# A change to a kernel

A Trainium2 kernel in raw Bass. Each change is traced through the code before it is run; then its result is given, and at the end why.

## The inputs

From the reference program:

~~~python
D_MODEL = 1024
BATCH = 1
SEQ = 256
DEPTH = 2
GLA_HEADS = 4
GLA_VW = D_MODEL // 2
GLA_DV = GLA_VW // GLA_HEADS
GLA_KW = GLA_VW // 2
GLA_DK = GLA_KW // GLA_HEADS
GLA_LORA = 16
GLA_TAU = 16.0
GLA_CHUNK = 64
RWKV_W = D_MODEL - GLA_VW
RWKV_HEAD = 64
RWKV_HEADS = RWKV_W // RWKV_HEAD
RWKV_W_LORA = 32
RWKV_A_LORA = 32
RWKV_G_LORA = 96
RWKV_LNX_EPS = 64e-5
ATT_HEADS = 8
ATT_HEAD = D_MODEL // ATT_HEADS
IDX_HEADS = 8
IDX_DIM = 64
TOPK_MAX = 256
Q_BLOCK = 128
ROPE_THETA = 10000.0
NEG = -1e30
PEER_HEADS = 8
PEER_DKEY = 128
PEER_NKEYS = 128
PEER_N_EXPERTS = PEER_NKEYS * PEER_NKEYS
PEER_TOPK = 16
PEER_TOKEN_BLOCK = 128
DN_ALPHA = (2 * DEPTH) ** 0.25
DN_BETA = (8 * DEPTH) ** -0.25
LN_EPS = 1e-5
N_EVEN = (DEPTH + 1) // 2
N_ODD = DEPTH // 2
GLA_SPLITS = (GLA_KW, GLA_KW, GLA_VW, GLA_VW, GLA_LORA)
RWKV_SPLITS = (RWKV_W, RWKV_W, RWKV_W, RWKV_W_LORA, RWKV_A_LORA, RWKV_G_LORA)
GLA_IN = sum(GLA_SPLITS)
RWKV_IN = sum(RWKV_SPLITS)
F32 = jnp.float32
def setup_inputs(seed=0):
    out = dict(first_inputs(seed))
    for name, value in second_inputs(seed + 1).items():
        if name != "x":
            out[name + "_2"] = value
    return out
def setup_inputs(seed=0):
    import zlib
    import numpy as np
    out = dict(_drawn_inputs(seed))
    spreads = {}
    factors = {'gla_a_b': 3.246,
     'rwkv_w2': 8.0,
     'rwkv_lnx_b': 2.705,
     'norm_mix_g_2': 3.392,
     'conv_b_2': 11.827,
     'conv_ln_g_2': 18.013,
     'conv_ln_b_2': 16.28,
     'hgrn_onorm_g_2': 8.0,
     'norm_xa_g_2': 8.0,
     'norm_mem_g_2': 7.655,
     'router_group_b_2': 64.0,
     'router_expert_b_2': 43.904,
     'final_norm_g_2': 7.858,
     'norm_ffn_g_2': 8.0,
     'router_group_w_2': 3.857,
     'router_expert_w_2': 3.713,
     'moe_w_gate_2': 3.492,
     'moe_w_up_2': 3.306,
     'moe_w_down_2': 3.3}
    for name, (base, spread) in spreads.items():
        noise = np.random.default_rng([zlib.crc32(name.encode()), seed]).standard_normal(out[name].shape)
        drawn = base * np.exp(spread * noise) if base else spread * noise
        out[name] = jnp.asarray(drawn.astype(out[name].dtype))
    for name, factor in factors.items():
        out[name] = (out[name] * factor).astype(out[name].dtype)
    return out
~~~

## The kernel

This version passes the check below. Parts that the changes do not touch are left out, as marked.

~~~python
from contextlib import ExitStack
import numpy as np
import concourse.bass as bass
from concourse import mybir
ALU = mybir.AluOpType
ACT = mybir.ActivationFunctionType
AXX = mybir.AxisListType.X
F32 = mybir.dt.float32
U32 = mybir.dt.uint32
I32 = mybir.dt.int32
F32R = mybir.dt.float32r
P = 128
T = 256
TT = T // P
# ... lines 15 to 30 left out
SLOT = 4096
NSLOT = 4
JC = 2
# ... lines 34 to 70 left out
FIX = ["gqk", "gsm", "gv", "gg", "rr", "rk", "rv", "eo0", "eo1", "pq00", "pq01",
# ... lines 72 to 75 left out
SEQ = {}
# ... lines 77 to 111 left out
def two_blocks(nc, x, mem, consts, cols, rows, small, subk, wfix, peer, moe, gtab, ctab, kvtab, out):
    ring_at = -(-nc.sbuf_base // 32) * 32
    ring = nc.alloc_sbuf_tensor("ring", [P, NSLOT, SLOT], F32)
# ... lines 115 to 128 left out
    arena = nc.alloc_sbuf_tensor("arena", [P, 23800], F32)
    rounded = nc.alloc_sbuf_tensor_at("rounded", [P, 23800], F32R, offset=arena_at)
    ps = nc.alloc_psum_tensor("ps", [P, 8, 512], F32)
    htab = nc.dram_tensor("hidden_table", (P, NKEYS * T), F32).ap()
    ytab = nc.dram_tensor("expert_rows", ((NEXP + 3) * P, D), F32).ap()
    def A(off, *shape):
        n = 1
        for d in shape:
            n *= d
        v = arena[:, off:off + n]
        if len(shape) == 2:
            return v.rearrange("p (a b) -> p a b", a=shape[0])
        if len(shape) == 3:
            return v.rearrange("p (a b c) -> p a b c", a=shape[0], b=shape[1])
        return v
# ... lines 144 to 156 left out
    def bank(b, *shape):
        v = ps[:, b, :]
        n = 1
        for d in shape:
            n *= d
        v = v[:, 0:n] if shape else v
        if len(shape) == 2:
            return v.rearrange("p (a b) -> p a b", a=shape[0])
        if len(shape) == 3:
            return v.rearrange("p (a b c) -> p a b c", a=shape[0], b=shape[1])
        return v
    def over(ap, axis, n):
        v = ap.unsqueeze(axis)
        s = list(v.shape)
        s[axis] = n
        return v.to_broadcast(s)
    def along(ap, n):
        return over(ap, len(ap.shape), n)
    ident = K("ident")
    sems = {}
    def S(name):
        if name not in sems:
            sems[name] = nc.alloc_semaphore(name)
        return sems[name]
# ... lines 181 to 193 left out
    at_seq = {n: name for name, n in SEQ.items() if name in FIX}
# ... lines 195 to 214 left out
        for tt in range(TT):
# ... lines 216 to 220 left out
    def take_transposed(dve, dst, use, gain=None):
        for tt in range(TT):
            for q in range(2):
                g = 2 * tt + q
                dve.wait_ge(S("rows_turned"), ROWS_T[use] + g + 1)
                if gain is None:
                    dve.tensor_copy(dst[:, 4 * q:4 * q + 4, tt * P:(tt + 1) * P], bank(g, 4, P)).then_inc(S("rows_taken"), 1)
# ... lines 228 to 236 left out
    def pe_tokens(pe, w, c0, n, lhs, tt, b, kd=KD):
# ... lines 238 to 243 left out
    def layer_norm_rows(dve, key, n_parts, src, width, eps, tmp):
# ... lines 245 to 251 left out
        for i in range(n_parts):
            link(dve.tensor_scalar(src(i), src(i), tmp[:, i, 12:13], tmp[:, i, 15:16], ALU.subtract, ALU.mult))
# ... lines 254 to 256 left out
    def dve_rms(dve, key, src, width, rs, tmp, dst):
        link(dve.tensor_tensor(tmp, src, src, ALU.mult))
# ... lines 259 to 262 left out
        return dve.tensor_tensor(dst, src, along(rs, width), ALU.mult)
# ... lines 264 to 267 left out
    rt, at, bt, kt, bh, kh = (A(o, 4, T) for o in (8192, 9216, 10240, 12048, 13072, 14096))
# ... lines 269 to 276 left out
    ko_tok = A(20496, TT, T)
    AT = A(21008, 2, 4, P)
    Sg = A(22032, 3, 4, P)
    dec = A(23568, 2, 4)
    ms = A(23576, 8)
# ... lines 282 to 290 stand in the diff
    Uu, Yy = A(16144, TT, 512), A(17168, TT, 512)
    Spad = A(18192, 4, 8, 64)
    T1 = A(20240, 4, 64)
    ysq = A(20496, TT, 512)
    bonus = A(23600, 16)
# ... lines 296 to 321 left out
    def even_tensor(pe):
# ... lines 323 to 326 left out
        mm, ev = S("ein_mm"), S("ein_ev")
# ... lines 328 to 364 left out
        for tt in range(TT):
# ... lines 366 to 387 left out
        for tt in range(TT):
# ... lines 389 to 402 left out
        mm, ev = S("rw_mm"), S("rw_ev")
        pe.wait_ge(S("ein_ev"), 14)
        pe.wait_ge(S("even_scalar"), EVEN_ACT["rw_small"])
        for n, (w, src, kp) in enumerate((("w2", 0, 32), ("a2", 1, 32))):
            for i in range(4):
                last = pe.matmul(ps[:, 2 * n + i // 2, (i % 2) * T:(i % 2 + 1) * T], sw(w, kp)[:, i * P:(i + 1) * P],
                                 rsm[0:kp, src, 0:T], start=True, stop=True)
            last.then_inc(mm, 1)
        pe.wait_ge(S("even_vector"), EVEN_DVE["gla_state"])
        for tt in range(TT):
# ... lines 413 to 416 left out
        for tt in range(TT):
# ... lines 418 to 422 left out
        for i in range(4):
            for tt in range(TT):
                o = (i % 2) * T + tt * P
                last = pe.matmul(ps[:, i // 2, o:o + P], kinv[:, 8 * tt + 2 * i:8 * tt + 2 * i + 2, :].rearrange("p h e -> p (h e)"),
                                 ident,
                                 start=True, stop=True)
        last.then_inc(mm, 1)
        pe.wait_ge(S("even_vector"), EVEN_DVE["rw_rk"])
        for tt in range(TT):
            for i in range(4):
                o = 8 * tt + 2 * i
# ... lines 434 to 521 stand in the diff
                pe.wait_ge(ev, 2 * c)
                for h in range(8):
                    last = pe.matmul(ps[q, 0, 64 * h:64 * h + 64], AhT[:, h // 2, 64 * c:64 * c + 64],
                                     Spad[:, c, h, :], start=True, stop=True)
                last.then_inc(mm, 1)
            if c < NC64 - 1:
                pe.wait_ge(ev, 2 * c + 1)
                for i in range(4):
                    last = pe.matmul(ps[:, 1, i * P:(i + 1) * P], bhtok[q, tt, i * P:(i + 1) * P],
# ... lines 531 to 533 left out
        for tt in range(TT):
            for h in range(8):
                i, p = h // 2, h % 2
                pe.matmul(ps[:, 4 + tt, 64 * h:64 * h + 64], BR[:, i, (2 * p + tt) * P:(2 * p + tt + 1) * P],
                          Uu[:, tt, 64 * h:64 * h + 64], start=True, stop=False, skip_group_check=True)
                for c in range(2 * tt, 2 * tt + 2):
                    if c > 0:
                        q = 64 * (c % 2)
                        last = pe.matmul(ps[q:q + 64, 4 + tt, 64 * h:64 * h + 64], rt[:, i, 64 * c:64 * c + 64],
# ... lines 543 to 553 left out
    def even_scalar(act):
        mm, ev = S("ein_mm"), S("ein_ev")
        act.wait_ge(mm, 1)
        act.copy(gqT, bank(0, 2, T)).then_inc(ev, 1)
        act.wait_ge(mm, 2)
        act.copy(gkT, bank(1, 2, T)).then_inc(ev, 1)
# ... lines 560 to 562 left out
        act.copy(rsm[0:32, 0, 1:T + 1], ps[0:32, 2, T:2 * T]).then_inc(ev, 1)
        act.wait_ge(mm, 4)
        act.copy(rsm[0:32, 1, 1:T + 1], ps[0:32, 3, 0:T])
        act.copy(rsm[0:96, 2, 1:T + 1], ps[0:96, 3, T:2 * T]).then_inc(ev, 1)
# ... lines 567 to 572 left out
        for g in range(4, 6):
            act.wait_ge(mm, g + 1)
            act.copy(gv[:, g - 4, :], bank(g % 4)).then_inc(ev, 1)
# ... lines 576 to 583 left out
        for g in range(8, 14):
            act.wait_ge(mm, g + 1)
            n, h = (g - 8) // 2, g % 2
            act.copy(raw[n][:, 2 * h:2 * h + 2, 1:T + 1], bank(g % 4, 2, T)).then_inc(ev, 1)
# ... lines 588 to 590 left out
        act.wait_ge(S("rw_mm"), 1)
# ... lines 592 to 595 left out
        act.wait_ge(S("rw_mm"), 2)
# ... lines 597 to 599 left out
        act.wait_ge(S("rw_mm"), 3)
        for tt in range(TT):
            last = act.copy(g_sb[:, tt, :], bank(4 + 2 * tt))
        last.then_inc(S("even_scalar"), 1)
        act.wait_ge(S("rw_mm"), 4)
        act.activation(ps[:, 0, 0:16], ps[:, 0, 0:16], ACT.Sqrt).then_inc(S("even_scalar"), 1)
        act.wait_ge(S("even_vector"), EVEN_DVE["rw_L"])
        act.activation(rt, L_, ACT.Exp)
        act.activation(at, at, ACT.Exp)
        act.activation(bt, L_, ACT.Exp, scale=-1.0)
        act.activation(bh, bh, ACT.Exp)
# ... lines 611 to 644 stand in the diff
        std_on_scalar(act, "ln0", lnst[:, :, 14:15])
    def even_vector(dve):
        take_transposed(dve, xT, "xt0")
        dve.wait_ge(S("gz_mm"), 1)
        dve.wait_ge(S("small_in"), 48)
        for i in range(2):
# ... lines 651 to 655 left out
        for i in range(2):
            for c in range(NC64):
                q = slice(c * C64, (c + 1) * C64)
# ... lines 659 to 668 left out
        mm, ev = S("gla_mm"), S("gla_ev")
# ... lines 670 to 672 left out
        for h2 in range(2):
            dve.wait_ge(mm, 2 + h2)
            dve.copy_predicated(AT[:, h2], over(K("incl64").bitcast(U32), 1, 4), bank(6 + h2, 4, P)).then_inc(ev, 1)
        def mix(n):
            name, dst = (("mu_r", r_), ("mu_k", k_), ("mu_v", v_))[n]
# ... lines 678 to 706 left out
        for tt in range(TT):
# ... lines 708 to 738 left out
        dve.wait_ge(S("rw_mm"), 5)
# ... lines 740 to 745 left out
        dve.tensor_tensor(rt, rt, r_, ALU.mult)
        dve.scalar_tensor_tensor(at, kk_, -1.0, at, ALU.mult, ALU.mult)
        link(dve.tensor_tensor(kt, k_, bt, ALU.mult))
        dve.tensor_tensor(bt, a_, bt, ALU.mult)
        link(dve.tensor_tensor(kh, k_, bh, ALU.mult))
        link(dve.tensor_tensor(bh, a_, bh, ALU.mult))
        dve.wait_ge(S("rw_mm"), 6)
# ... lines 753 to 758 left out
        link(dve.reciprocal(ms, ms))
        o8 = o_gla.rearrange("p a (h e) -> p (a h) e", e=P)
        link(dve.tensor_tensor(o8, o8, along(ms, P), ALU.mult))
        link(dve.tensor_tensor(o8, o8, over(rowS[:, 0:P], 1, 8), ALU.mult))
        dve.wait_ge(S("ein_ev"), 8)
        link(dve.tensor_tensor(cat[:, :, 0:512], o_gla, gg, ALU.mult))
# ... lines 765 to 820 stand in the diff
            q, tt = slice(64 * (c % 2), 64 * (c % 2) + 64), c // 2
            if c == 0:
                dve.tensor_copy(Uu[q, 0, :], TNV[q, 0, :]).then_inc(ev, 1)
            else:
                n_mm += 1
                dve.wait_ge(mm, n_mm)
                dve.tensor_tensor(Uu[q, tt, :], ps[q, 0, :], TNV[q, tt, :], ALU.add).then_inc(ev, 1)
            if c < NC64 - 1:
                kv = KV[:, :, 64 * c:64 * c + 64]
                if c > 0:
                    for p in range(2):
                        s = slice(64 * p, 64 * p + 64)
# ... lines 833 to 838 left out
                for p in range(2):
                    s = slice(64 * p, 64 * p + 64)
# ... lines 841 to 844 left out
        for tt in range(TT):
            dve.wait_ge(mm, n_mm + 1 + tt)
            last = dve.tensor_tensor(Yy[:, tt, :], bank(4 + tt), Yv[:, tt, :], ALU.add)
# ... lines 848 to 904 left out
        for tt in range(TT):
# ... lines 906 to 924 left out
        for tt in range(TT):
# ... lines 926 to 931 left out
    def take_memory_group(act, g):
        b = 5 if g == 7 else 4 + g % 4
        act.wait_ge(S("memory_mm"), 4 + g + 1)
        if g < 4:
            dst = kv_out[:, 512 * g:512 * g + 512]
        else:
            dst = kv_out.rearrange("p (a d) -> p a d", a=TT)[:, g % 2, 512 * (g // 2 - 2):512 * (g // 2 - 1)]
        if g == 4:
            act.wait_ge(S("kv_stored"), 16)
        act.copy(dst, bank(b)).then_inc(S("memory_ev"), 1)
# ... lines 942 to 946 left out
        for tt in range(TT):
# ... lines 948 to 953 left out
        for tt in range(TT):
# ... lines 955 to 961 left out
    SHARE = TG // 8
    BLOCK = JG // JC
    NB = 4
    EXP_AT, SLOTS_AT, GATES_FROM, GATES_TO = 23, 30, 32, 60
    MEMORY_AT = 20
    def groups_at(c):
        first, many = GATES_FROM, GATES_TO - GATES_FROM
# ... lines 969 to 975 left out
        pe.matmul(dst, lh, rh, start=start, stop=False, **kw)
        pe.matmul(dst, lh, rl_, start=False, stop=False, **kw)
        return pe.matmul(dst, ll, rh, start=False, stop=stop, **kw)
# ... lines 979 to 1003 left out
        for tt in range(TT):
# ... lines 1005 to 1066 left out
    def peer_scalar(act, l):
        hb, gb = PEER_SLOTS * l, GROUPS * l
        def round_x():
            act.wait_ge(S("rows_taken"), ROWS_T[f"xtp{l}"] + 4)
            act.copy(xT_hi, xT[:, :, :]).then_inc(S("x_hi"), 1)
        round_x()
        for g in range(4):
            act.wait_ge(S("pq_mm"), 4 * l + g + 1)
            act.copy(qTp[:, 2 * g:2 * g + 2, :], bank(4 + g, 2, T)).then_inc(S("pq_ev"), 1)
        for b in range(8):
            tt, c, h4 = b // 4, b // 2 % 2, b % 2
            act.wait_ge(S("psc_mm"), 8 * l + b + 1)
            act.copy(s_sb[:, tt, 8 * c + 4 * h4:8 * c + 4 * h4 + 4, :], bank(b, 4, P)).then_inc(S("psc_ev"), 1)
        def split_u(c, j):
# ... lines 1081 to 1085 left out
            act.copy(u_hi[m % NB], u_raw(c, j)).then_inc(S("w1_hi"), 1)
        def gelu(c):
# ... lines 1088 to 1091 left out
            at = c % BLOCK * JC
            act.activation(h_out[q % 2][:, at:at + JC, :], bank(c % 2, JC, T), ACT.Gelu).then_inc(S("h_gelu"), 1)
# ... lines 1094 to 1097 left out
        def take_gates(g):
# ... lines 1099 to 1102 left out
            u, at = g % 2, g % SHARE * 8
# ... lines 1104 to 1108 left out
        def split_v(c, j):
# ... lines 1110 to 1116 left out
            act.copy(v_hi[m % NB], v_raw(c, j)).then_inc(S("w2_hi"), 1)
        def round_coef(c):
# ... lines 1119 to 1123 left out
            at = c % BLOCK * JC
            act.copy(coef_hi[c % 2], h_in[c // BLOCK % 2][:, at:at + JC, :]).then_inc(S("coef_hi"), 1)
# ... lines 1126 to 1152 left out
    def peer_vector(dve, l):
# ... lines 1154 to 1192 left out
        for tt in range(TT):
# ... lines 1194 to 1199 left out
        for tt in range(TT):
# ... lines 1201 to 1234 left out
        def one_hots(g):
# ... lines 1236 to 1238 left out
            dve.tensor_tensor(ohJ[u], over(K("iota"), 1, 8), along(JT[:, t8], P), ALU.is_equal).then_inc(S("g_j"), 1)
# ... lines 1240 to 1249 left out
        def product(c):
# ... lines 1251 to 1253 left out
            at = c % BLOCK * JC
# ... lines 1255 to 1261 left out
        def residue_coef(c):
            at = c % BLOCK * JC
# ... lines 1264 to 1276 left out
        for tt in range(TT):
# ... lines 1278 to 1286 left out
    def load_peer(sp, l):
        hb, gb = PEER_SLOTS * l, GROUPS * l
        def load_u(c):
            if c >= 4:
                sp.wait_ge(S("w1_lo"), JC * (hb + c - 3))
            elif c % 2 == 0:
                last = before_peer[l]
                name, count = used[at_seq[last - (last - (3, 0)[c // 2]) % NSLOT]]
                sp.wait_ge(S(name), count)
            sp.dma_start(half_slot(c % 4), peer[hb + c, :, 0:2048]).then_inc(half_full[c % 4], 16)
        def load_v(c):
            if c >= 8:
                sp.wait_ge(S("w2_lo"), JC * (hb + c - 7))
            elif c < 4:
                sp.wait_ge(S("w1_lo"), JC * (hb + PEER_SLOTS - 4 + c + 1))
            elif c < 6:
                for q in range(2):
                    sp.wait_ge(h_stored[q], 16 * (8 * l + 8))
            else:
                sp.wait_ge(S("h_mm"), JC * (hb + PEER_SLOTS))
            sp.dma_start(half_slot(c % 8), peer[hb + c, :, 2048:4096]).then_inc(half_full[c % 8], 16)
        def load_block(b):
            q = b % 2
            if b >= 2:
                sp.wait_ge(S("coef"), hb + BLOCK * (b - 1))
            else:
                for n in range(2):
                    sp.wait_ge(g_stored[n], 16 * (4 * l + 4))
            sp.wait_ge(h_stored[q], 16 * (8 * l + b // 2 + 1))
# ... lines 1316 to 1334 left out
        for tt in range(TT):
# ... lines 1336 to 1361 left out
        for tt in range(TT):
# ... lines 1363 to 1365 left out
        for n, src in enumerate((k_rot, ki_rot)):
# ... lines 1367 to 1372 left out
        for tt in range(TT):
# ... lines 1374 to 1427 left out
        for n, (dst, b, w) in enumerate(((qi_raw, 4, 512), (kv_raw, 6, 328), (q_raw[:, :, 0:512], 0, 512),
                                         (q_raw[:, :, 512:1024], 2, 512))):
# ... lines 1430 to 1433 left out
        for tt in range(TT):
# ... lines 1435 to 1451 left out
        def rotate(dst, src, n, half, cs, sn, dup=1):
# ... lines 1453 to 1463 left out
        for tt in range(TT):
# ... lines 1465 to 1476 left out
        for tt in range(TT):
# ... lines 1478 to 1501 left out
        for tt in range(TT):
# ... lines 1503 to 1571 left out
        mm, ev = S("in2_mm"), S("in2_ev")
# ... lines 1573 to 1611 left out
        for tt in range(TT):
# ... lines 1613 to 1617 left out
        for tt in range(TT):
            for h in range(4):
                last = pe.transpose(ps[:, 4 + tt, h * P:(h + 1) * P], kd[:, h, tt * P:(tt + 1) * P], ident)
        mm, ev = S("h2_mm"), S("h2_ev")
# ... lines 1622 to 1631 left out
        for tt in range(TT):
# ... lines 1633 to 1642 left out
        for tt in range(TT):
# ... lines 1644 to 1647 left out
        for tt in range(TT):
# ... lines 1649 to 1653 left out
        for tt in range(TT):
# ... lines 1655 to 1665 left out
    def mix2_scalar(act):
# ... lines 1667 to 1674 left out
        for name in IN2:
            dst, fn = dsts[name]
# ... lines 1677 to 1717 left out
    def mix2_vector(dve):
# ... lines 1719 to 1776 left out
        for tt in range(TT):
# ... lines 1778 to 1782 left out
        dve.tensor_tensor(cu, cu, over(rowS[:, 512:1024], 1, TT), ALU.add).then_inc(S("cv"), 1)
# ... lines 1784 to 1786 left out
        for tt in range(TT):
# ... lines 1788 to 1792 left out
        mm, ev = S("h2_mm"), S("h2_ev")
# ... lines 1794 to 1812 left out
        for tt in range(TT):
# ... lines 1814 to 1822 left out
        for tt in range(TT):
# ... lines 1824 to 1859 left out
        mm, ev = S("xa_mm"), S("xa_ev")
# ... lines 1861 to 1872 left out
        for tt in range(TT):
# ... lines 1874 to 1880 left out
        for tt in range(TT):
# ... lines 1882 to 1899 left out
    def xa_scalar(act):
        act.wait_ge(S("variance"), NORM["nx"])
        act.activation(rsx, rsx, ACT.Sqrt).then_inc(S("deviation"), 1)
        for g in range(4):
            act.wait_ge(S("xa_mm"), g + 1)
            act.copy(qxT[:, 2 * g:2 * g + 2, :], bank(4 + g, 2, T)).then_inc(S("xa_ev"), 1)
# ... lines 1906 to 1922 left out
        for tt in range(TT):
# ... lines 1924 to 1939 left out
    R_AT = 12288 + 16 * COLS_S
# ... lines 1941 to 1947 left out
    both = A(R_AT + 392, TT, 32)
    cnt, upto, before, over_, nth = (A(R_AT + 456 + 32 * n, 32) for n in range(5))
# ... lines 1950 to 1973 left out
    UNITS = []
# ... lines 1975 to 1983 left out
    def unit_raw(m):
        kind, b, i = UNITS[m]
# ... lines 1986 to 1994 left out
        for tt in range(TT):
# ... lines 1996 to 2057 left out
    def moe_scalar(act):
        act.wait_ge(S("variance"), NORM["nf"])
        act.activation(rsm2[:, 0, :], rsm2[:, 0, :], ACT.Sqrt).then_inc(S("deviation"), 1)
        def split_hi(m):
            kind, b, i = UNITS[m]
            if i == 0:
                act.wait_ge(*moe_full(kind, b))
            if m >= NUNIT:
                act.wait_ge(S("mo_used"), m - NUNIT + 1)
            act.copy(w_hi[m % NUNIT], unit_raw(m)).then_inc(S("mo_hi"), 1)
        def window_hi(b):
            if b > 0:
                act.wait_ge(S("mo_used"), first_done(b - 1))
            at = act.value_load(tab_i[0:1, b:b + 1], min_val=0, max_val=2 * T)
            act.copy(x_hi_b, xs_hi[:, :, bass.ds(at, WINDOW)].bitcast(F32)).then_inc(S("mo_x_hi"), 1)
        act.wait_ge(S("nf"), 1)
        act.copy(xn_hi, xn[:, :, :]).then_inc(S("xn_hi"), 1)
# ... lines 2075 to 2095 left out
        def hidden_hi(b):
# ... lines 2097 to 2099 left out
            act.copy(h_hi, bank(4)).then_inc(S("mo_h_hi"), 1)
        def take_rows(b):
# ... lines 2102 to 2104 left out
            act.copy(m_out, ps[:, 6:8, :].rearrange("p b n -> p (b n)")).then_inc(S("mo_out"), 1)
# ... lines 2106 to 2131 left out
    def moe_vector(dve):
# ... lines 2133 to 2145 left out
        def window_lo(b):
            if b > 0:
                dve.wait_ge(S("mo_used"), first_done(b - 1))
            at = dve.value_load(tab_i[0:1, b:b + 1], min_val=0, max_val=2 * T)
            dve.tensor_copy(x_lo_b, xs_lo[:, :, bass.ds(at, WINDOW)].bitcast(F32)).then_inc(S("mo_x_lo"), 1)
# ... lines 2151 to 2162 left out
        for tt in range(TT):
            last = dve.max(v8[:, tt, :], ing[:, tt, :])
        link(last)
        for tt in range(TT):
# ... lines 2167 to 2190 left out
        for tt in range(TT):
            last = dve.tensor_scalar(to_sorted[:, tt, :], iota512, pos[0][:, tt:tt + 1], None, ALU.is_equal)
        link(last)
        for tt in range(TT):
# ... lines 2195 to 2290 left out
    def load_moe(sp):
        base = SEQ["moe"]
        def load(n, of):
            s = (base + n) % NSLOT
            sp.dma_start(ring[:, s, :], of).then_inc(full[s], 16)
        def weights(kind, b):
            at = ("gate", "up", "down").index(kind)
            if b < NEXP:
                return moe[3 * b + at]
            return moe[bass.ds(spare[b - NEXP] * 3 + at, 1)].rearrange("a p s -> (a p) s")
        spare = []
        for n, (kind, b) in enumerate(CHUNKS):
            if n < NSLOT:
                name, count = used[at_seq[base + n - NSLOT]]
                sp.wait_ge(S(name), count)
            else:
                sp.wait_ge(S("mo_lo"), UNIT_NO[CHUNKS[n - NSLOT] + (3,)] + 1)
            if b == NEXP and not spare:
                sp.wait_ge(S("tables"), 1)
                spare += [sp.value_load(eq_i[0:1, q:q + 1], min_val=0, max_val=NEXP - 1) for q in range(3)]
            load(n, weights(kind, b))
# ... lines 2312 to 2314 left out
    def store(sp):
        sp.wait_ge(S("out_ready"), 1)
        sp.dma_start(out.rearrange("(a p) d -> p a d", p=P), fo).then_inc(S("stored"), 16)
        sp.wait_ge(S("stored"), 16)
    def load_fixed(sp, first, last):
        for n in range(first, last):
# ... lines 2321 to 2326 stand in the diff
            name = at_seq[n]
            s = SMALL_CHUNK.get(name, SLOT)
            sp.dma_start(ring[:, n % NSLOT, 0:s], wfix[FIX.index(name), :, 0:s]).then_inc(full[n % NSLOT], 16)
    with block_ctx as block:
        @block.sync
        def _(sp):
            load_fixed(sp, 0, after_peer[0])
            load_peer(sp, 0)
            load_fixed(sp, after_peer[0], after_peer[1])
            load_peer(sp, 1)
            load_fixed(sp, after_peer[1], SEQ["moe"])
            load_moe(sp)
            store(sp)
# ... lines 2340 to 2383 left out
def kernel(**inputs):
# ... lines 2385 to 2418 left out
    at = {"gqk": ew[:, 0:512], "gv": ew[:, 512:1024], "gg": ew[:, 1024:1536],
# ... lines 2420 to 2425 left out
        at[name] = w2[:, 512 * i:512 * i + 512]
# ... lines 2427 to 2459 left out
~~~

## The check

Each version is built for the chip and then run in the instruction-level simulator with its race detector on. The run must end, and the outputs must be finite and agree with the reference within bounds. A version can fail by a data race, a semaphore race, a deadlock, NaN or inf, wrong values, a read of memory that it has not written, or a refusal by the build. The simulator fills memory that was never written with NaN and refuses most reads of bytes that still belong to an earlier tile. The race detector takes semaphore waits and drains, with what follows from them, as order. Queue order serves between TensorE's matmuls and transposes, except in the row-tile case below; on another engine it does not order a compute instruction's write after an earlier compute instruction's read, whatever the distance. It also counts as data races, when nothing orders them, two engines on one PSUM bank and 32-partition quadrant, reads included; two matmuls from different row tiles of one tiling mode into one bank and quadrant; and two Pool instructions in which different Q7 cores both read or both write the same 16 partitions, the cores being counted from each operand's start partition. A wait on an engine's compute instruction covers its earlier compute instructions. Most reads of SBUF or PSUM bytes last written under another tensor's name are refused, padding included.

## Change 1, to the kernel above

~~~diff
--- before.py
+++ after.py
@@ -282,9 +282,28 @@
     gv = lnrow[:, 0, :].rearrange("p (a b) -> p a b", a=TT)
     gg = lnrow[:, 1, :].rearrange("p (a b) -> p a b", a=TT)
     cat = xT[:, :, :].rearrange("p k t -> p (k t)").rearrange("p (a b) -> p a b", a=TT)
-    (Wd, Md, Wo, R, W2, M2, W4, M4, M8, Td, Nt, KR) = (A(16144 + 512 * n, 2, TT, P) for n in range(12))
-    atok, khtok = A(22288, TT, P), A(22544, TT, P)
-    Xnv = A(22800, 2, TT, 64)
+    class Pair:
+        pass
+    def pair_of_heads(u):
+        v = Pair()
+        at_, flat = (arena[:, :], 16144) if u == 0 else (ring[:, 1:3, :].rearrange("p s n -> p (s n)"), 0)
+        def take(n):
+            nonlocal flat
+            flat += n
+            return at_[:, flat - n:flat]
+        (v.Wd, v.Md, v.Wo, v.R, v.W2, v.M2, v.W4, v.M4, v.M8, v.Td, v.Nt, v.KR) = (
+            take(512).rearrange("p (a b t) -> p a b t", a=2, b=TT) for n in range(12))
+        v.atok, v.khtok = (take(256).rearrange("p (a t) -> p a t", a=TT) for n in range(2))
+        v.Xnv = take(256).rearrange("p (a b e) -> p a b e", a=2, b=TT)
+        v.b = 4 * u
+        v.mm, v.ev, v.ea = (S(f"pair_{kind}{u}") for kind in ("mm", "ev", "ea"))
+        return v
+    pairs = [pair_of_heads(u) for u in range(2)]
+    PAIR_PE = {step: n + 1 for n, step in enumerate(
+        ["turned", "unit", "keys", "square", "fourth", "kr", "eighth", "r8", "rt", "off", "off2", "off3", "values", "ends"])}
+    PAIR_DVE = {step: n + 1 for n, step in enumerate(
+        ["diag", "R", "off", "keys", "M2", "R2", "KR", "R4", "R8", "Td", "W2", "R10", "R11", "Xnv", "Yv", "AhT"])}
+    PAIR_ACT = {step: n + 1 for n, step in enumerate(["turned", "W2", "M4", "M8", "W4", "M2", "KV", "TNV"])}
     BR = A(0, 4, 2 * TT * P)
     Yv, TNV, AhT, bhtok, KV = A(3072, TT, 512), A(4096, TT, 512), A(5120, 4, T), A(6144, TT, 512), A(7168, 4, 4 * 64)
     vtok = gv
@@ -434,88 +453,112 @@
                 last = pe.matmul(ps[:, 2, o:o + 2], tmp_[:, i, tt * P:(tt + 1) * P], K("ind2"), start=True, stop=True)
         last.then_inc(mm, 1)
         pe.wait_ge(S("even_vector"), EVEN_DVE["rw_tilde"])
-        ea = S("rw_ea")
         def products(b, left, right):
             for p in range(2):
                 for tt in range(TT):
                     o = (2 * p + tt) * P
                     last = pe.matmul(ps[:, b, o:o + P], left[:, p, tt, :], right[:, p, tt, :], start=True, stop=True)
             return last
-        for i in range(4):
-            e = 16 * i
-            a = 8 * i
-            if i > 0:
-                pe.wait_ge(ev, e)
-                pe.wait_ge(ea, a)
+        def turned(v, i):
+            if i > 1:
+                pe.wait_ge(v.ev, 16)
+                pe.wait_ge(v.ea, 8)
             for n, src in enumerate((at, bh, kh, v_)):
                 for tt in range(TT):
                     o = (2 * (n % 2) + tt) * P
-                    last = pe.transpose(ps[:, n // 2, o:o + P], src[:, i, tt * P:(tt + 1) * P], ident)
-            last.then_inc(mm, 1)
-            for n, (left, right) in enumerate(((bt, at), (at, bt), (kt, at), (bt, rt), (kt, rt))):
+                    last = pe.transpose(ps[:, v.b + n // 2, o:o + P], src[:, i, tt * P:(tt + 1) * P], ident)
+            last.then_inc(v.mm, 1)
+        def cross(v, i, first, pairs_):
+            for n, (left, right) in enumerate(pairs_):
                 for p in range(2):
                     q = slice(64 * p, 64 * p + 64)
                     for tt in range(TT):
-                        b, o = 2 + 2 * (n // 2) + p, (2 * (n % 2) + tt) * P
-                        last = pe.matmul(ps[:, b, o:o + P], left[q, i, tt * P:(tt + 1) * P],
-                                         right[q, i, tt * P:(tt + 1) * P], start=True, stop=True)
-            last.then_inc(mm, 1)
-            pe.wait_ge(ev, e + 1)
-            pe.wait_ge(ea, a + 1)
-            products(0, Md, Wd)
-            products(1, Wd, Md).then_inc(mm, 1)
-            pe.wait_ge(ev, e + 4)
-            pe.wait_ge(ea, a + 2)
-            products(2, M2, R)
-            products(3, M2, W2)
-            products(4, W2, M2).then_inc(mm, 1)
-            pe.wait_ge(ev, e + 5)
-            pe.wait_ge(ea, a + 3)
-            products(5, M4, R)
-            products(6, W4, M4).then_inc(mm, 1)
-            pe.wait_ge(ev, e + 6)
-            pe.wait_ge(ea, a + 4)
-            products(7, M8, R).then_inc(mm, 1)
-            pe.wait_ge(ev, e + 7)
+                        last = pe.matmul(ps[:, v.b + first + p, (2 * n + tt) * P:(2 * n + tt + 1) * P],
+                                         left[q, i, tt * P:(tt + 1) * P], right[q, i, tt * P:(tt + 1) * P],
+                                         start=True, stop=True)
+            last.then_inc(v.mm, 1)
+        def unit(v, i):
+            cross(v, i, 2, ((bt, at), (at, bt)))
+        def keys(v, i):
+            pe.wait_ge(v.ea, 8 * (i // 2) + PAIR_ACT["turned"])
+            cross(v, i, 0, ((kt, at), (bt, rt)))
+        def square(v, i):
+            pe.wait_ge(v.ev, 16 * (i // 2) + PAIR_DVE["off"])
+            products(v.b + 2, v.Md, v.Wd)
+            products(v.b + 3, v.Wd, v.Md).then_inc(v.mm, 1)
+        def fourth(v, i):
+            pe.wait_ge(v.ev, 16 * (i // 2) + PAIR_DVE["M2"])
+            pe.wait_ge(v.ea, 8 * (i // 2) + PAIR_ACT["W2"])
+            products(v.b, v.M2, v.R)
+            products(v.b + 1, v.M2, v.W2)
+            products(v.b + 2, v.W2, v.M2).then_inc(v.mm, 1)
+        def kr(v, i):
+            for p in range(2):
+                q = slice(64 * p, 64 * p + 64)
+                for tt in range(TT):
+                    last = pe.matmul(ps[:, v.b + 3, (2 * p + tt) * P:(2 * p + tt + 1) * P],
+                                     kt[q, i, tt * P:(tt + 1) * P], rt[q, i, tt * P:(tt + 1) * P], start=True, stop=True)
+            last.then_inc(v.mm, 1)
+        def eighth(v, i):
+            pe.wait_ge(v.ev, 16 * (i // 2) + PAIR_DVE["R2"])
+            pe.wait_ge(v.ea, 8 * (i // 2) + PAIR_ACT["M4"])
+            products(v.b, v.M4, v.R)
+            products(v.b + 1, v.W4, v.M4).then_inc(v.mm, 1)
+        def r8(v, i):
+            pe.wait_ge(v.ev, 16 * (i // 2) + PAIR_DVE["R4"])
+            pe.wait_ge(v.ea, 8 * (i // 2) + PAIR_ACT["M8"])
+            products(v.b + 2, v.M8, v.R).then_inc(v.mm, 1)
+        def r_turned(v, i):
+            pe.wait_ge(v.ev, 16 * (i // 2) + PAIR_DVE["R8"])
             for p in range(2):
                 for tt in range(TT):
                     o = (2 * p + tt) * P
-                    last = pe.transpose(ps[:, 0, o:o + P], R[:, p, tt, :], ident)
-            last.then_inc(mm, 1)
-            pe.wait_ge(ev, e + 8)
-            products(1, Wo, Td)
-            products(2, Td, Wo).then_inc(mm, 1)
-            pe.wait_ge(ev, e + 9)
-            pe.wait_ge(ea, a + 5)
-            products(3, W2, R)
-            products(4, W4, W2).then_inc(mm, 1)
-            pe.wait_ge(ev, e + 10)
-            pe.wait_ge(ea, a + 6)
-            products(5, M2, R).then_inc(mm, 1)
+                    last = pe.transpose(ps[:, v.b, o:o + P], v.R[:, p, tt, :], ident)
+            last.then_inc(v.mm, 1)
+        def off(v, i):
+            pe.wait_ge(v.ev, 16 * (i // 2) + PAIR_DVE["Td"])
+            products(v.b + 1, v.Wo, v.Td)
+            products(v.b + 2, v.Td, v.Wo).then_inc(v.mm, 1)
+        def off2(v, i):
+            pe.wait_ge(v.ev, 16 * (i // 2) + PAIR_DVE["W2"])
+            pe.wait_ge(v.ea, 8 * (i // 2) + PAIR_ACT["W4"])
+            products(v.b, v.W2, v.R)
+            products(v.b + 3, v.W4, v.W2).then_inc(v.mm, 1)
+        def off3(v, i):
+            pe.wait_ge(v.ev, 16 * (i // 2) + PAIR_DVE["R10"])
+            pe.wait_ge(v.ea, 8 * (i // 2) + PAIR_ACT["M2"])
+            products(v.b + 1, v.M2, v.R).then_inc(v.mm, 1)
+        def values(v, i):
             for p in range(2):
                 for tt in range(TT):
                     o = (2 * p + tt) * 64
                     vv = vtok[:, tt, i * P + 64 * p:i * P + 64 * p + 64]
-                    pe.matmul(ps[:, 6, o:o + 64], Nt[:, p, tt, :], vv, start=True, stop=True)
-                    pe.matmul(ps[:, 6, 256 + o:256 + o + 64], KR[:, p, tt, :], vv, start=True, stop=True)
+                    pe.matmul(ps[:, v.b + 2, o:o + 64], v.Nt[:, p, tt, :], vv, start=True, stop=True)
+                    pe.matmul(ps[:, v.b + 2, 256 + o:256 + o + 64], v.KR[:, p, tt, :], vv, start=True, stop=True)
             for c in range(NC64):
                 q, tt = slice(64 * (c % 2), 64 * (c % 2) + 64), c // 2
                 for p in range(2):
-                    last = pe.matmul(ps[64 * p:64 * p + 64, c % 2, 64 * tt:64 * tt + 64],
-                                     khtok[q, tt, 64 * p:64 * p + 64],
+                    last = pe.matmul(ps[64 * p:64 * p + 64, v.b + 3 * (c % 2), 64 * tt:64 * tt + 64],
+                                     v.khtok[q, tt, 64 * p:64 * p + 64],
                                      vtok[q, tt, i * P + 64 * p:i * P + 64 * p + 64], start=True, stop=True)
-            last.then_inc(mm, 1)
-            pe.wait_ge(ev, e + 13)
+            last.then_inc(v.mm, 1)
+        def ends(v, i):
+            pe.wait_ge(v.ev, 16 * (i // 2) + PAIR_DVE["Xnv"])
             for p in range(2):
                 for tt in range(TT):
                     o = (2 * p + tt) * 64
-                    pe.matmul(ps[:, 2, o:o + 64], R[:, p, tt, :], Xnv[:, p, tt, :], start=True, stop=True)
-                    last = pe.matmul(ps[64 * p:64 * p + 64, 7, tt * P:(tt + 1) * P], atok[:, tt, 64 * p:64 * p + 64],
-                                     R[:, p, tt, :], start=True, stop=True)
-            last.then_inc(mm, 1)
+                    pe.matmul(ps[:, v.b + 1, o:o + 64], v.R[:, p, tt, :], v.Xnv[:, p, tt, :], start=True, stop=True)
+                    last = pe.matmul(ps[64 * p:64 * p + 64, v.b + 1, 256 + tt * P:256 + (tt + 1) * P],
+                                     v.atok[:, tt, 64 * p:64 * p + 64], v.R[:, p, tt, :], start=True, stop=True)
+            last.then_inc(v.mm, 1)
+        for i in (0, 2):
+            for step in (turned, unit, keys, square, fourth, kr, eighth, r8, r_turned, off, off2, off3, values, ends):
+                for u in range(2):
+                    step(pairs[u], i + u)
         mm, ev = S("ch_mm"), S("ch_ev")
-        pe.wait_ge(S("rw_ev"), 64)
-        pe.wait_ge(S("rw_ea"), 32)
+        for v in pairs:
+            pe.wait_ge(v.ev, 32)
+            pe.wait_ge(v.ea, 16)
         for c in range(NC64):
             q, tt = slice(64 * (c % 2), 64 * (c % 2) + 64), c // 2
             if c > 0:
@@ -611,34 +654,46 @@
         act.activation(lamC, L_.rearrange("p i (c t) -> p i c t", t=C64)[:, :, :, C64 - 1], ACT.Exp).then_inc(S("even_scalar"), 1)
         act.wait_ge(S("variance"), NORM["gla"])
         act.activation(ms, ms, ACT.Sqrt).then_inc(S("deviation"), 1)
-        mm, ea = S("rw_mm"), S("rw_ea")
-        for i in range(4):
-            m = 7 + 12 * i
-            def take(step, *pairs):
-                act.wait_ge(mm, m + step)
-                for dst, b in pairs:
-                    last = act.copy(dst.rearrange("p a b t -> p (a b t)"), bank(b))
-                last.then_inc(ea, 1)
-            act.wait_ge(mm, m)
-            act.copy(atok, bank(0, 4, P)[:, 0:2])
-            act.copy(bhtok[:, :, i * P:(i + 1) * P], bank(0, 4, P)[:, 2:4])
-            act.copy(khtok, bank(1, 4, P)[:, 0:2])
-            act.copy(vtok[:, :, i * P:(i + 1) * P], bank(1, 4, P)[:, 2:4]).then_inc(ea, 1)
-            take(2, (W2, 0))
-            take(3, (M4, 4), (W4, 3))
-            take(4, (M8, 6))
-            take(7, (W4, 2))
-            take(8, (M2, 4))
-            act.wait_ge(mm, m + 10)
+        def take(v, i, step, *moved):
+            act.wait_ge(v.mm, 14 * (i // 2) + PAIR_PE[step])
+            for dst, b in moved:
+                last = act.copy(dst.rearrange("p a b t -> p (a b t)"), bank(v.b + b))
+            last.then_inc(v.ea, 1)
+        def turned(v, i):
+            act.wait_ge(v.mm, 14 * (i // 2) + PAIR_PE["turned"])
+            act.copy(v.atok, bank(v.b, 4, P)[:, 0:2])
+            act.copy(bhtok[:, :, i * P:(i + 1) * P], bank(v.b, 4, P)[:, 2:4])
+            act.copy(v.khtok, bank(v.b + 1, 4, P)[:, 0:2])
+            act.copy(vtok[:, :, i * P:(i + 1) * P], bank(v.b + 1, 4, P)[:, 2:4]).then_inc(v.ea, 1)
+        def take_kv(v, i):
+            act.wait_ge(v.mm, 14 * (i // 2) + PAIR_PE["values"])
             kv4 = KV[:, i, :].rearrange("p (t c e) -> p t c e", t=2, c=2)
             for c2 in range(2):
-                last = act.copy(kv4[:, :, c2, :], bank(c2, 2, 64))
-            last.then_inc(ea, 1)
-            act.wait_ge(mm, m + 11)
+                last = act.copy(kv4[:, :, c2, :], bank(v.b + 3 * c2, 2, 64))
+            last.then_inc(v.ea, 1)
+        def take_ends(v, i):
+            act.wait_ge(v.mm, 14 * (i // 2) + PAIR_PE["ends"])
             for tt in range(TT):
-                o = ps[:, 2, 0:256].rearrange("p (a b e) -> p a b e", a=2, b=TT)[:, :, tt, :]
+                o = ps[:, v.b + 1, 0:256].rearrange("p (a b e) -> p a b e", a=2, b=TT)[:, :, tt, :]
                 last = act.copy(TNV[:, tt, i * P:(i + 1) * P].rearrange("p (a e) -> p a e", a=2), o)
-            last.then_inc(ea, 1)
+            last.then_inc(v.ea, 1)
+        for i in (0, 2):
+            for u, v in enumerate(pairs):
+                turned(v, i + u)
+            for u, v in enumerate(pairs):
+                take(v, i + u, "square", (v.W2, 2))
+            for u, v in enumerate(pairs):
+                take(v, i + u, "fourth", (v.M4, 1), (v.W4, 2))
+            for u, v in enumerate(pairs):
+                take(v, i + u, "eighth", (v.M8, 1))
+            for u, v in enumerate(pairs):
+                take(v, i + u, "off", (v.W4, 2))
+            for u, v in enumerate(pairs):
+                take(v, i + u, "off2", (v.M2, 3))
+            for u, v in enumerate(pairs):
+                take_kv(v, i + u)
+            for u, v in enumerate(pairs):
+                take_ends(v, i + u)
         std = S("deviation")
         act.wait_ge(S("variance"), NORM["lnx"])
         act.activation(lst[:, 1, :], lst[:, 1, :], ACT.Sqrt).then_inc(std, 1)
@@ -765,56 +820,81 @@
         mm, ev = S("rw_mm"), S("rw_ev")
         def mask(name, n=TT):
             return over(K(name), 1, n)
-        for i in range(4):
-            m = 7 + 12 * i
-            dve.wait_ge(mm, m + 1)
-            bk = [[bank(2 + 2 * n + p, 4, P) for n in range(3)] for p in range(2)]
+        def flat(m_):
+            return m_.rearrange("p a b t -> p (a b t)")
+        def at_step(v, i, step):
+            dve.wait_ge(v.mm, 14 * (i // 2) + PAIR_PE[step])
+        def masked(v, i):
+            at_step(v, i, "unit")
             for p in range(2):
-                dve.tensor_tensor(Wd[:, p], bk[p][0][:, 0:2], mask("up16"), ALU.mult)
-                last = dve.tensor_tensor(Md[:, p], bk[p][0][:, 2:4], mask("low16"), ALU.mult)
-            last.then_inc(ev, 1)
-            dve.wait_ge(ev, 16 * i + 1)
-            R4 = R.rearrange("p a b t -> p (a b) t")
-            dve.tensor_tensor(R4, Wd.rearrange("p a b t -> p (a b) t"), over(ident, 1, 4), ALU.add).then_inc(ev, 1)
+                dve.tensor_tensor(v.Wd[:, p], bank(v.b + 2 + p, 4, P)[:, 0:2], mask("up16"), ALU.mult)
+                last = dve.tensor_tensor(v.Md[:, p], bank(v.b + 2 + p, 4, P)[:, 2:4], mask("low16"), ALU.mult)
+            last.then_inc(v.ev, 1)
+            dve.wait_ge(v.ev, 16 * (i // 2) + PAIR_DVE["diag"])
+            dve.tensor_tensor(v.R.rearrange("p a b t -> p (a b) t"), v.Wd.rearrange("p a b t -> p (a b) t"),
+                              over(ident, 1, 4), ALU.add).then_inc(v.ev, 1)
             for p in range(2):
-                dve.tensor_tensor(Wo[:, p], bk[p][0][:, 0:2], mask("upoff"), ALU.mult)
-                dve.tensor_tensor(Nt[:, p], bk[p][1][:, 0:2], mask("strict64"), ALU.mult)
-                dve.tensor_tensor(BR[:, i, 2 * p * P:(2 * p + 2) * P].rearrange("p (a b) -> p a b", a=2),
-                                  bk[p][1][:, 2:4], mask("incl64"), ALU.mult)
-                last = dve.tensor_tensor(KR[:, p], bk[p][2][:, 0:2], mask("incl64"), ALU.mult)
-            last.then_inc(ev, 1)
-            def flat(m_):
-                return m_.rearrange("p a b t -> p (a b t)")
-            dve.wait_ge(mm, m + 2)
-            dve.tensor_copy(flat(M2), bank(1)).then_inc(ev, 1)
-            dve.wait_ge(mm, m + 3)
-            dve.tensor_tensor(flat(R), flat(R), bank(2), ALU.add).then_inc(ev, 1)
-            dve.wait_ge(ev, 16 * i + 5)
-            dve.wait_ge(mm, m + 4)
-            dve.tensor_tensor(flat(R), flat(R), bank(5), ALU.add).then_inc(ev, 1)
-            dve.wait_ge(ev, 16 * i + 6)
-            dve.wait_ge(mm, m + 5)
-            dve.tensor_tensor(flat(R), flat(R), bank(7), ALU.add).then_inc(ev, 1)
-            dve.wait_ge(mm, m + 6)
-            dve.tensor_copy(flat(Td), bank(0)).then_inc(ev, 1)
-            dve.wait_ge(mm, m + 7)
-            dve.tensor_copy(flat(W2), bank(1)).then_inc(ev, 1)
-            dve.wait_ge(mm, m + 8)
-            dve.tensor_tensor(flat(R), flat(R), bank(3), ALU.add).then_inc(ev, 1)
-            dve.wait_ge(ev, 16 * i + 10)
-            dve.wait_ge(mm, m + 9)
-            dve.tensor_tensor(flat(R), flat(R), bank(5), ALU.add).then_inc(ev, 1)
-            dve.wait_ge(mm, m + 10)
-            dve.tensor_copy(Xnv, ps[:, 6, 0:256].rearrange("p (a b e) -> p a b e", a=2, b=TT)).then_inc(ev, 1)
+                last = dve.tensor_tensor(v.Wo[:, p], bank(v.b + 2 + p, 4, P)[:, 0:2], mask("upoff"), ALU.mult)
+            last.then_inc(v.ev, 1)
+        def masked_keys(v, i):
+            at_step(v, i, "keys")
+            for p in range(2):
+                dve.tensor_tensor(v.Nt[:, p], bank(v.b + p, 4, P)[:, 0:2], mask("strict64"), ALU.mult)
+                last = dve.tensor_tensor(BR[:, i, 2 * p * P:(2 * p + 2) * P].rearrange("p (a b) -> p a b", a=2),
+                                         bank(v.b + p, 4, P)[:, 2:4], mask("incl64"), ALU.mult)
+            last.then_inc(v.ev, 1)
+        def moved(v, i, step, dst, b):
+            at_step(v, i, step)
+            dve.tensor_copy(flat(dst), bank(v.b + b)).then_inc(v.ev, 1)
+        def added(v, i, step, b, before):
+            at_step(v, i, step)
+            dve.wait_ge(v.ev, 16 * (i // 2) + PAIR_DVE[before])
+            dve.tensor_tensor(flat(v.R), flat(v.R), bank(v.b + b), ALU.add).then_inc(v.ev, 1)
+        def masked_kr(v, i):
+            at_step(v, i, "kr")
+            dve.tensor_tensor(v.KR.rearrange("p a b t -> p (a b) t"), bank(v.b + 3, 4, P), mask("incl64", 4), ALU.mult)\
+               .then_inc(v.ev, 1)
+        def take_values(v, i):
+            at_step(v, i, "values")
+            dve.tensor_copy(v.Xnv, ps[:, v.b + 2, 0:256].rearrange("p (a b e) -> p a b e", a=2, b=TT)).then_inc(v.ev, 1)
             for tt in range(TT):
-                o = ps[:, 6, 256:512].rearrange("p (a b e) -> p a b e", a=2, b=TT)[:, :, tt, :]
+                o = ps[:, v.b + 2, 256:512].rearrange("p (a b e) -> p a b e", a=2, b=TT)[:, :, tt, :]
                 last = dve.tensor_copy(Yv[:, tt, i * P:(i + 1) * P].rearrange("p (a e) -> p a e", a=2), o)
-            last.then_inc(ev, 1)
-            dve.wait_ge(mm, m + 11)
-            dve.tensor_copy(AhT[:, i, :], ps[:, 7, 0:T]).then_inc(ev, 3)
+            last.then_inc(v.ev, 1)
+        def take_ends(v, i):
+            at_step(v, i, "ends")
+            dve.tensor_copy(AhT[:, i, :], ps[:, v.b + 1, 256:512]).then_inc(v.ev, 1)
+        for i in (0, 2):
+            for u, v in enumerate(pairs):
+                masked(v, i + u)
+            for u, v in enumerate(pairs):
+                masked_keys(v, i + u)
+            for u, v in enumerate(pairs):
+                moved(v, i + u, "square", v.M2, 3)
+            for u, v in enumerate(pairs):
+                added(v, i + u, "fourth", 0, "R")
+            for u, v in enumerate(pairs):
+                masked_kr(v, i + u)
+            for u, v in enumerate(pairs):
+                added(v, i + u, "eighth", 0, "R2")
+            for u, v in enumerate(pairs):
+                added(v, i + u, "r8", 2, "R4")
+            for u, v in enumerate(pairs):
+                moved(v, i + u, "rt", v.Td, 0)
+            for u, v in enumerate(pairs):
+                moved(v, i + u, "off", v.W2, 1)
+            for u, v in enumerate(pairs):
+                added(v, i + u, "off2", 0, "R8")
+            for u, v in enumerate(pairs):
+                added(v, i + u, "off3", 1, "R10")
+            for u, v in enumerate(pairs):
+                take_values(v, i + u)
+            for u, v in enumerate(pairs):
+                take_ends(v, i + u)
         mm, ev = S("ch_mm"), S("ch_ev")
-        dve.wait_ge(S("rw_ev"), 64)
-        dve.wait_ge(S("rw_ea"), 32)
+        for v in pairs:
+            dve.wait_ge(v.ev, 32)
+            dve.wait_ge(v.ea, 16)
         link(dve.memset(Spad, 0.0))
         n_mm = 0
         for c in range(NC64):
@@ -2321,6 +2401,8 @@
             peer_done = [l for l in range(2) if 0 <= n - after_peer[l] < NSLOT]
             for l in peer_done:
                 sp.wait_ge(S("w2_lo"), JC * (PEER_SLOTS * l + PEER_SLOTS - 6 + 2 * (n - after_peer[l])))
+            if at_seq[n] in ("pq00", "pq01"):
+                sp.wait_ge(pairs[1].mm, 28)
             if n >= NSLOT and not peer_done:
                 name, count = used[at_seq[n - NSLOT]]
                 sp.wait_ge(S(name), count)
~~~

### Trace

1. Hunks in order.
 - Buffers: the single scratch set (`Wd`…`KR`, `atok`, `khtok`, `Xnv`) becomes two `Pair` objects. Pair 0 lies in the arena from 16144, pair 1 in `ring[:, 1:3, :]`. Bank base is `v.b = 4*u`; semaphores are `pair_mm/ev/ea{u}`.
 - TensorE: 14 steps per pair of heads, interleaved over u, i in (0, 2).
 - ScalarE: 8 increments of `ea` per trip. VectorE: 16 intended increments of `ev` per trip.
 - `ch` waits become `v.ev >= 32`, `v.ea >= 16`.
 - SP: `pq00`/`pq01` loads wait on `pairs[1].mm >= 28`.

2. Does `take` build? `class Pair` is a plain object. `nonlocal flat` binds to `flat` of `pair_of_heads`, assigned by tuple unpacking. `take(n)` moves flat and returns `at_[:, flat-n:flat]`. In the generator `take(512).rearrange(...) for n in range(12)`, `take` is a closure, which is legal. The pattern "p (a b t) -> p a b t" with a=2, b=2 gives t=128. Sizes are 12*512 = 6144, then 2*256 = 512, then 256, in all 6912. Pair 0 runs 16144 to 23056; the old `atok` was 16144+6144 = 22288, `khtok` 22544, `Xnv` 22800, the same addresses. Pair 1 needs 6912 of the 8192 floats in slots 1 and 2. `Xnv` 256 = 2*2*64. The fits close.

3. Do the increments of `ev` add up to 16? PAIR_DVE: diag 1, R 2, off 3, keys 4, M2 5, R2 6, KR 7, R4 8, R8 9, Td 10, W2 11, R10 12, R11 13, Xnv 14, Yv 15, AhT 16. VectorE's order: `masked` 3, `masked_keys` 4, M2 5, added fourth 6, `masked_kr` 7, eighth 8, r8 9, Td 10, W2 11, off2 12, off3 13, values 14 and 15, ends 16. All match. ScalarE: turned, W2, M4/W4 at "fourth", M8 at "eighth", W4 at "off", M2 at "off2", KV, TNV, eight in all. PAIR_ACT names M4=3, M8=4, W4=5, M2=6 match. TensorE: turned 1, unit 2, keys 3, square 4, fourth 5, kr 6, eighth 7, r8 8, rt 9, off 10, off2 11, off3 12, values 13, ends 14. All match, and the last is 28.

4. PSUM banks, relative to `v.b`, i=0.
 - turned writes 0, 1; unit writes 2, 3.
 - keys waits `ea` 1, the ScalarE reads of 0 and 1, then writes 0, 1. VectorE reads them afterwards.
 - square waits `ev` 3, the reads of 2 and 3, then writes 2, 3. ScalarE copies 2 to W2, VectorE copies 3 to M2: different banks.
 - fourth waits `ev` 5, which covers keys reads of 0 and 1 and M2's read of 3, and `ea` 2, the read of 2; it writes 0, 1, 2.
 - kr writes 3, last read by M2, covered by `ev` 5 already waited on the same queue.
 - eighth waits `ev` 6 (read of 0) and `ea` 3 (reads of 1, 2); writes 0, 1.
 - r8 waits `ev` 8 (read of 0, and KR's read of 3) and `ea` 4 (read of 1); writes 2, free since `ea` 3.
 - rt waits `ev` 9 and writes 0, read by R4 at 8. off waits `ev` 10 and writes 1 and 2: 1 read by M8 (`ea` 4), 2 read by R8 (`ev` 9).
 - off2 waits `ev` 11 and `ea` 5; writes 0 (Td's read at 10) and 3 (KR's at 7). off3 waits `ev` 12, `ea` 6; writes 1 (W2's read, 11).
 - values has no wait; writes 2 (W4's read, `ea` 5), 0 (off2's add, `ev` 12) and 3 (M2's read, `ea` 6).
 - ends waits `ev` 14 and writes bank 1, read by R11 at 13.
 Every reuse closes.

5. ends readers: ScalarE reads bank 1 columns 0:256 for TNV and VectorE reads columns 256:512 of the same bank for AhT, both gated only by `mm` >= 14. The old code had these in banks 2 and 7. Neither waits on the other: ScalarE's `take_ends` waits on `mm` "ends"; VectorE's `at_step(v, i, "ends")` likewise. Does something else order them? ScalarE before `take_ends` does `take_kv`, which waits "values"; VectorE's last wait besides is "ends". No `ea` wait stands anywhere in VectorE's loop, and no `ev` wait in ScalarE's. Both read all 128 partitions of bank `v.b + 1`. The Trainium skill's PSUM page states that ScalarE reading against VectorE reading one bank and quadrant raises the collision too, disjoint columns included; the check counts it as a data race.

6. The values step: ScalarE reads banks 0 and 3, VectorE bank 2. No sharing. In "fourth" VectorE reads 0, ScalarE 1 and 2; "eighth" VectorE 0, ScalarE 1; "off" VectorE 1, ScalarE 2; "off2" VectorE 0, ScalarE 3. These are clean, so the ends step stands alone among the shared banks.

7. Buffer hazards. W4 is rewritten by ScalarE at "off" after eighth read it: off's `mm` follows. W2 is rewritten by VectorE at "off", after fourth's reads. M2 is rewritten at "off2" by ScalarE; fourth read it earlier. ScalarE's write of W2 at 2 and VectorE's at 11 are ordered through `mm` 10, since TensorE waited `ea` 2. values reads Nt (`ev` 4), KR (`ev` 7), `vtok` and `khtok` (`ea` 1): all covered. ends reads `atok`, R (`ev` 13) and Xnv.
 For i=2, `turned` waits `ev` 16 and `ea` 8, so all of the pair's scratch is free in TensorE's view, and later writers follow `mm`. `if i > 1` skips pair 1's i=1; its first write to banks 4 and 5 follows earlier use of bank 4+2*tt by g_sb copies, covered by the `rw_tilde` wait as far as the printed lines show.

8. Pair 1 in ring slots 1 and 2: FIX begins gqk, gsm, gv, gg, rr, rk, rv, eo0, eo1, pq00, pq01, so sequence numbers 9 and 10 fall in slots 1 and 2 if the numbering follows FIX. The added wait `pairs[1].mm` >= 28 holds those loads until the last TensorE read; `rk` and `gv`/`rv` (5, 6, 2) were consumed before. Last TensorE reads of pair 1's scratch precede 28. ScalarE and VectorE do not read that scratch after it. The name is the ring's own tensor, so no alias refusal. Slots 1 and 2 hold rk and rv, read by matmuls whose results VectorE needed before `rw_tilde`; `used` itself is unprinted.

9. Deadlock question: ScalarE reaches pair 1 turned after pair 0 turned, as TensorE issues; VectorE's order `masked_kr` before "eighth" follows TensorE's kr before eighth. `added(..., "R")` waits are on own queue earlier increments. SP blocked at pq00 needs no later load, since eo0 and eo1 come before it. No cycle appears.

10. Weighing: numbering, banks between writer and reader, scratch reuse and the ring hand-over close. The ends step leaves ScalarE's TNV copies and VectorE's AhT copy reading bank `v.b + 1` on the same partitions, both released by the same increment, with no wait between them in either direction. That holds on every schedule, for both pairs, and is met in the first trip. The forecast is a data race by PSUM bank conflict.

Verdict before the run: it fails with a data race (chance of passing: 4 in 100).

### Result

The version failed with a data race.

~~~text
PsumBankConflict: PSUM bank conflict (core 0): PE WRITE(ps) and the earlier PE WRITE(ps) both use PSUM bank 3, partitions 0-31, and nothing orders them: the earlier instruction is PE instruction #378 and engine PE is only synchronized with PE instructions through #352. PSUM collision: two Tensor Engine matmuls from different row tiles (stationary operands at SBUF partitions 0 and 64, tiling mode 64x128) write the same PSUM bank quadrant (partitions 0-127 and 0-127) without ordering. The PE array runs different row tiles of one tiling mode concurrently; on trn2 this is NRT error 1004 (PSUM_COLLISION) at 4 or more fp32 columns per matmul and silently wrong sums at 1-2 columns.
Prior Instruction I-6193 :  PE Matmult out=[dt.float32@ps_set+1664:[[4096, 128], [1, 128]]] in=[dt.float32@arena_set+8320:[[23800, 64], [1, 128]], dt.float32@arena_set+12176:[[23800, 64], [1, 128]]] start_tensor_calc=True stop_tensor_calc=True tile_size=(64, 128) tile_position=(0, 0) 
Current Instruction I-6194 :  PE Matmult out=[dt.float32@ps_set+1792:[[4096, 128], [1, 128]]] in=[dt.float32@arena_set+1531392:[[23800, 64], [1, 128]], dt.float32@arena_set+1535248:[[23800, 64], [1, 128]]] start_tensor_calc=True stop_tensor_calc=True tile_size=(64, 128) tile_position=(64, 0) 
~~~

## Trying a fix

The message names two PE writes of bank 3, #378 being the earlier and PE synchronized only through #352. Columns 1664 and 1792 are 3 * 512 + 128 and 3 * 512 + 256: in the change's `kr`, the last matmul of p = 0 and the first of p = 1. Their operands start at partitions 0 and 64, so they are different row tiles of mode 64x128, and both go to `v.b + 3`. `cross` gives each p its own bank. Queue order does not serve here. The repair must separate the halves; no second bank is free after `fourth`, but `r8` waits `ev` 8, past a VectorE read of the first half at 7. Step 5's slip is mended too: TNV and AhT are read from one bank by two engines. AhT fits bank `v.b + 2` once Yv is taken.

~~~diff
--- before.py
+++ after.py
@@ -493,11 +493,12 @@
             products(v.b + 1, v.M2, v.W2)
             products(v.b + 2, v.W2, v.M2).then_inc(v.mm, 1)
+        def kr_half(v, i, p):
+            q = slice(64 * p, 64 * p + 64)
+            for tt in range(TT):
+                last = pe.matmul(ps[:, v.b + 3, (2 * p + tt) * P:(2 * p + tt + 1) * P],
+                                 kt[q, i, tt * P:(tt + 1) * P], rt[q, i, tt * P:(tt + 1) * P], start=True, stop=True)
+            return last
         def kr(v, i):
-            for p in range(2):
-                q = slice(64 * p, 64 * p + 64)
-                for tt in range(TT):
-                    last = pe.matmul(ps[:, v.b + 3, (2 * p + tt) * P:(2 * p + tt + 1) * P],
-                                     kt[q, i, tt * P:(tt + 1) * P], rt[q, i, tt * P:(tt + 1) * P], start=True, stop=True)
-            last.then_inc(v.mm, 1)
+            kr_half(v, i, 0).then_inc(v.mm, 1)
         def eighth(v, i):
             pe.wait_ge(v.ev, 16 * (i // 2) + PAIR_DVE["R2"])
@@ -508,4 +509,5 @@
             pe.wait_ge(v.ev, 16 * (i // 2) + PAIR_DVE["R4"])
             pe.wait_ge(v.ea, 8 * (i // 2) + PAIR_ACT["M8"])
+            kr_half(v, i, 1)
             products(v.b + 2, v.M8, v.R).then_inc(v.mm, 1)
         def r_turned(v, i):
@@ -544,10 +546,10 @@
             last.then_inc(v.mm, 1)
         def ends(v, i):
-            pe.wait_ge(v.ev, 16 * (i // 2) + PAIR_DVE["Xnv"])
+            pe.wait_ge(v.ev, 16 * (i // 2) + PAIR_DVE["Yv"])
             for p in range(2):
                 for tt in range(TT):
                     o = (2 * p + tt) * 64
                     pe.matmul(ps[:, v.b + 1, o:o + 64], v.R[:, p, tt, :], v.Xnv[:, p, tt, :], start=True, stop=True)
-                    last = pe.matmul(ps[64 * p:64 * p + 64, v.b + 1, 256 + tt * P:256 + (tt + 1) * P],
+                    last = pe.matmul(ps[64 * p:64 * p + 64, v.b + 2, 256 + tt * P:256 + (tt + 1) * P],
                                      v.atok[:, tt, 64 * p:64 * p + 64], v.R[:, p, tt, :], start=True, stop=True)
             last.then_inc(v.mm, 1)
@@ -851,8 +853,7 @@
             dve.wait_ge(v.ev, 16 * (i // 2) + PAIR_DVE[before])
             dve.tensor_tensor(flat(v.R), flat(v.R), bank(v.b + b), ALU.add).then_inc(v.ev, 1)
-        def masked_kr(v, i):
-            at_step(v, i, "kr")
-            dve.tensor_tensor(v.KR.rearrange("p a b t -> p (a b) t"), bank(v.b + 3, 4, P), mask("incl64", 4), ALU.mult)\
-               .then_inc(v.ev, 1)
+        def masked_kr(v, i, step, p):
+            at_step(v, i, step)
+            return dve.tensor_tensor(v.KR[:, p], bank(v.b + 3, 4, P)[:, 2 * p:2 * p + 2], mask("incl64"), ALU.mult)
         def take_values(v, i):
             at_step(v, i, "values")
@@ -864,5 +865,5 @@
         def take_ends(v, i):
             at_step(v, i, "ends")
-            dve.tensor_copy(AhT[:, i, :], ps[:, v.b + 1, 256:512]).then_inc(v.ev, 1)
+            dve.tensor_copy(AhT[:, i, :], ps[:, v.b + 2, 256:512]).then_inc(v.ev, 1)
         for i in (0, 2):
             for u, v in enumerate(pairs):
@@ -875,8 +876,9 @@
                 added(v, i + u, "fourth", 0, "R")
             for u, v in enumerate(pairs):
-                masked_kr(v, i + u)
+                masked_kr(v, i + u, "kr", 0).then_inc(v.ev, 1)
             for u, v in enumerate(pairs):
                 added(v, i + u, "eighth", 0, "R2")
             for u, v in enumerate(pairs):
+                masked_kr(v, i + u, "r8", 1)
                 added(v, i + u, "r8", 2, "R4")
             for u, v in enumerate(pairs):
~~~

The `ev` 8 wait orders the second half after the first in bank `v.b + 3`. Its VectorE read precedes increment 9, so `off2` and `values` find the bank and `KR` ready; all counts stay 14, 8 and 16. `ends` now waits 15, and the two engines read different banks. The khtok matmuls already use one bank per row tile. The remaining risk is a hidden fault in the ring hand-over or in lines left out. Chance of passing: 84 in 100.

The patched version gave wrong values.

~~~text
output 0 (1, 256, 1024): relative error 6.365e-02 (under 2e-2 is asked for); farthest at (0, 214, 240): 17.942502975463867 for -0.5827546715736389
~~~

### A second try, on top of the first

The first try's cause was right: the bank conflict is gone, and a fault that it hid now shows. The message gives only output 0, relative error 6.365e-02 where under 2e-2 is asked, farthest at (0, 214, 240). A matmul gives the left operand transposed times the right. In `fourth`, `products(v.b + 1, v.M2, v.W2)` is therefore the fourth power of the W side and `products(v.b + 2, v.W2, v.M2)` that of the M side. The old code took M4 from the bank of (W2, M2), 4, and W4 from that of (M2, W2), 3. The change's `take(v, i + u, "fourth", (v.M4, 1), (v.W4, 2))` swaps them, so `eighth` adds a wrong product to R and `M8` is on the wrong side too. The two bank numbers must be exchanged. The other printed steps move the old operands into the old buffers.

~~~diff
--- before.py
+++ after.py
@@ -686,5 +686,5 @@
                 take(v, i + u, "square", (v.W2, 2))
             for u, v in enumerate(pairs):
-                take(v, i + u, "fourth", (v.M4, 1), (v.W4, 2))
+                take(v, i + u, "fourth", (v.M4, 2), (v.W4, 1))
             for u, v in enumerate(pairs):
                 take(v, i + u, "eighth", (v.M8, 1))
~~~

With M4 from bank 2 and W4 from bank 1, `eighth` and `r8` compute the old products for both pairs in both trips. Both copies still run before the same `ea` increment 3, for which `eighth` waits before it writes either bank, so no order or count changes. The last run met no race or deadlock. What remains is a second wrong value that this one masks, in the ring hand-over or in left-out lines; the recount of the other steps makes that unlikely. Chance of passing: 94 in 100.

The patched version passed the check.

The run confirms both patches together, though the patched version was not run on a chip. The row tiles are ordered and the M4 and W4 banks exchanged, which is a cure; moving `AhT` was not tested alone. The price is a split `KR` product, its second half held until `ev` 8. "before it writes either bank" is false: `eighth` writes banks 0 and 1, while bank 2 waits for `r8`. The first forecast looked for the remaining risk in the ring or left-out lines, but it lay in the printed `take`.

## Why change 1 failed

By the check and the Trainium skill's PSUM page, different row tiles of one tiling mode may not write one bank and quadrant unordered, and queue order does not serve. The old kernel put the (kt, rt) product in banks 6 and 7, one per row tile. A chip would be harmed: the page gives error 1004 from 4 columns, and these write 128. The second fault's rule is that a renumbered bank must be read as the product it now holds.

The trace in hindsight. The forecast of a data race was right, but by a wrong cause: step 5's clash of ScalarE and VectorE at `ends`, not `kr`. That clash stands in the code but was never reported by itself; the patched version lacks it, reading `AhT` from `v.b + 2`.

Step 4, "Every reuse closes", is false: it passes `kr` as free once `M2` has been read and does not ask about the row tiles inside the step. Step 6, "stands alone among the shared banks", holds only for the reads of ScalarE and VectorE that it compares.

Step 10 carries step 4's claim on as "banks between writer and reader". Steps 3 and 4 checked counts and free banks, but not which product each bank held, so the exchanged M4 and W4 passed unseen.

Steps 7 and 8 rested partly on unprinted waits and numbering.

To carry over. When matmuls from different row tiles of one tiling mode (here operands from partitions 0 and 64) are packed into fewer PSUM banks, check that no two of these tiles write one bank and 32-partition quadrant unless the later waits for the earlier's completion; also recheck which product each renumbered bank holds.
